# HGRN2 intra-block score levels 32 and 64 computed from packed keys, with the interleaving schedule of the recurrent layer retuned

A Trainium2 kernel in Tile, reviewed for correctness before it was run.

## The reference

~~~python
import jax
import jax.numpy as jnp
from jax import lax
import numpy as np
D_MODEL = 2048
BATCH = 1
SEQ = 256
DEPTH = 2
LRU_WIDTH = D_MODEL // 2
LRU_HEADS = 4
LRU_BLOCK = LRU_WIDTH // LRU_HEADS
CONV_WIDTH = 4
LRU_C = 8.0
HGRN_WIDTH = D_MODEL // 2
HGRN_EXPAND = 128
HGRN_HEADS = HGRN_WIDTH // HGRN_EXPAND
HGRN_HEAD_V = HGRN_WIDTH // HGRN_HEADS
HGRN_CHUNK = 64
ATTN_HEADS = 16
HEAD_DIM = D_MODEL // ATTN_HEADS
ROPE_DIM = HEAD_DIM // 4
ROPE_THETA = 500000.0
DILATED_GROUPS = ((128, 1), (512, 4), (2048, 16))
DSWA_BLOCK = 128
D_FF = 4 * D_MODEL
NORM_EPS = 1e-6
N_EVEN = (DEPTH + 1) // 2
N_ODD = DEPTH // 2
IN_SPLITS = (LRU_WIDTH, 2 * LRU_WIDTH, 2 * LRU_WIDTH + HGRN_WIDTH,
             2 * LRU_WIDTH + 2 * HGRN_WIDTH, 2 * LRU_WIDTH + 3 * HGRN_WIDTH)
IN_COLS = 2 * LRU_WIDTH + 4 * HGRN_WIDTH
kernel_name = 'hybrid_rglru_hgrn2_dilated_swa'
F32 = jnp.float32
def rms_norm(x, gain):
    xf = x.astype(F32)
    y = xf * lax.rsqrt(jnp.mean(xf * xf, axis=-1, keepdims=True) + NORM_EPS)
    return (y * gain.astype(F32)).astype(x.dtype)
def causal_depthwise_conv(x, w, b):
    out = lax.conv_general_dilated(
        x, w[:, None, :].astype(x.dtype), window_strides=(1,),
        padding=[(CONV_WIDTH - 1, 0)], dimension_numbers=('NWC', 'WIO', 'NWC'),
        feature_group_count=x.shape[-1])
    return out + b.astype(x.dtype)
def rg_lru(xb, w_a, b_a, w_i, b_i, lam):
    bsz, seq, _ = xb.shape
    xf = xb.astype(F32)
    xh = xf.reshape(bsz, seq, LRU_HEADS, LRU_BLOCK)
    r = jax.nn.sigmoid(jnp.einsum('bshi,hij->bshj', xh, w_a.astype(F32)).reshape(bsz, seq, LRU_WIDTH)
                       + b_a.astype(F32))
    i = jax.nn.sigmoid(jnp.einsum('bshi,hij->bshj', xh, w_i.astype(F32)).reshape(bsz, seq, LRU_WIDTH)
                       + b_i.astype(F32))
    log_a = -LRU_C * r * jax.nn.softplus(-lam.astype(F32))
    a = jnp.exp(log_a)
    u = jnp.sqrt(-jnp.expm1(2.0 * log_a)) * (i * xf)
    def combine(left, right):
        a_l, h_l = left
        a_r, h_r = right
        return a_l * a_r, a_r * h_l + h_r
    _, h = lax.associative_scan(combine, (a, u), axis=1)
    return h
def hgrn2(q_raw, f_raw, v_raw, g_raw, lower_bound, g_norm):
    bsz, seq, _ = q_raw.shape
    n_chunks = seq // HGRN_CHUNK
    q = jax.nn.silu(q_raw.astype(F32))
    fz = f_raw.astype(F32)
    log_f = jnp.log(lower_bound + (1.0 - lower_bound) * jax.nn.sigmoid(fz))
    k = (1.0 - lower_bound) * jax.nn.sigmoid(-fz)
    def to_chunks(t, d):
        return t.reshape(bsz, n_chunks, HGRN_CHUNK, HGRN_HEADS, d).transpose(1, 0, 3, 2, 4)
    xs = (to_chunks(q, HGRN_EXPAND), to_chunks(k, HGRN_EXPAND),
          to_chunks(log_f, HGRN_EXPAND), to_chunks(v_raw.astype(F32), HGRN_HEAD_V))
    causal = jnp.tril(jnp.ones((HGRN_CHUNK, HGRN_CHUNK), dtype=bool))[None, None, :, :, None]
    def chunk_step(state, inp):
        qc, kc, gc, vc = inp
        b = jnp.cumsum(gc, axis=2)
        b_last = b[:, :, -1:, :]
        o_inter = jnp.einsum('bhtk,bhkv->bhtv', qc * jnp.exp(b), state)
        decay = jnp.exp(jnp.where(causal, b[:, :, :, None, :] - b[:, :, None, :, :], -jnp.inf))
        scores = jnp.einsum('bhtk,bhsk,bhtsk->bhts', qc, kc, decay)
        o_intra = jnp.einsum('bhts,bhsv->bhtv', scores, vc)
        new_state = (jnp.exp(b_last[:, :, 0, :])[..., None] * state
                     + jnp.einsum('bhsk,bhsv->bhkv', kc * jnp.exp(b_last - b), vc))
        return new_state, o_inter + o_intra
    state0 = jnp.zeros((bsz, HGRN_HEADS, HGRN_EXPAND, HGRN_HEAD_V), F32)
    _, o = lax.scan(chunk_step, state0, xs)
    o = o.transpose(1, 0, 3, 2, 4).reshape(bsz, seq, HGRN_HEADS, HGRN_HEAD_V)
    o = o * lax.rsqrt(jnp.mean(o * o, axis=-1, keepdims=True) + NORM_EPS)
    o = o.reshape(bsz, seq, HGRN_WIDTH) * g_norm.astype(F32)
    return o * jax.nn.silu(g_raw.astype(F32))
def recurrent_mixers(h, w_in, conv_w, conv_b, w_a, b_a, w_i, b_i, lam, lower_bound, g_norm, w_out):
    proj = h @ w_in
    x_lru, y_lru, q_h, f_h, v_h, g_h = jnp.split(proj, list(IN_SPLITS), axis=-1)
    lru = rg_lru(causal_depthwise_conv(x_lru, conv_w, conv_b), w_a, b_a, w_i, b_i, lam)
    lru = lru * jax.nn.gelu(y_lru.astype(F32), approximate=True)
    hg = hgrn2(q_h, f_h, v_h, g_h, lower_bound, g_norm)
    mixed = jnp.concatenate([lru, hg], axis=-1).astype(h.dtype)
    return mixed @ w_out
def partial_rope(t, positions):
    half = ROPE_DIM // 2
    inv_freq = 1.0 / (ROPE_THETA ** (jnp.arange(half, dtype=F32) * (2.0 / ROPE_DIM)))
    ang = positions.astype(F32)[:, :, None, None] * inv_freq
    cos, sin = jnp.cos(ang), jnp.sin(ang)
    t1 = t[..., :half]
    t2 = t[..., half:ROPE_DIM]
    return jnp.concatenate([t1 * cos - t2 * sin, t2 * cos + t1 * sin, t[..., ROPE_DIM:]], axis=-1)
def dilated_branch(q, k, v, window, dilation):
    bsz, seq, nh, hd = q.shape
    n_dist = window // dilation
    qb = DSWA_BLOCK
    length = seq // dilation
    nb = -(-length // qb)
    lp = nb * qb
    groups = bsz * dilation
    def to_sub(t):
        t = t.reshape(bsz, length, dilation, nh, hd).transpose(0, 2, 3, 1, 4).reshape(groups, nh, length, hd)
        t = jnp.pad(t, ((0, 0), (0, 0), (0, lp - length), (0, 0)))
        return t.reshape(groups, nh, nb, qb, hd)
    def band(t):
        prev = jnp.pad(t, ((0, 0), (0, 0), (1, 0), (0, 0), (0, 0)))[:, :, :-1]
        return jnp.concatenate([prev, t], axis=3)
    def from_sub(t):
        t = t.reshape(groups, nh, lp, -1)[:, :, :length]
        return t.reshape(bsz, dilation, nh, length, -1).transpose(0, 3, 1, 2, 4).reshape(bsz, seq, nh, -1)
    qs = to_sub(q)
    kb = band(to_sub(k))
    vb = band(to_sub(v))
    s = jnp.einsum('ghnqd,ghnkd->ghnqk', qs, kb)
    qi = jnp.arange(qb)[:, None]
    kj = jnp.arange(2 * qb)[None, :]
    dist = qi - kj + qb
    key_idx = jnp.arange(nb)[:, None, None] * qb - qb + kj[None]
    mask = (dist >= 0) & (dist <= n_dist) & (key_idx >= 0)
    s = jnp.where(mask, s, -jnp.inf)
    m = jnp.max(s, axis=-1)
    p = jnp.exp(s - m[..., None])
    l = jnp.sum(p, axis=-1)
    o = jnp.einsum('ghnqk,ghnkd->ghnqd', p, vb)
    return from_sub(m), from_sub(l), from_sub(o)
def dilated_attention(h, positions, w_qkv, w_o):
    bsz, seq, _ = h.shape
    qkv = (h @ w_qkv).astype(F32).reshape(bsz, seq, 3, ATTN_HEADS, HEAD_DIM)
    q = partial_rope(qkv[:, :, 0], positions) * (HEAD_DIM ** -0.5)
    k = partial_rope(qkv[:, :, 1], positions)
    v = qkv[:, :, 2]
    branches = [dilated_branch(q, k, v, w, d) for (w, d) in DILATED_GROUPS]
    m_max = branches[0][0]
    for br in branches[1:]:
        m_max = jnp.maximum(m_max, br[0])
    w0 = jnp.exp(branches[0][0] - m_max)
    num = w0 * branches[0][2]
    den = w0 * branches[0][1]
    for m_b, l_b, o_b in branches[1:]:
        w_b = jnp.exp(m_b - m_max)
        num = num + w_b * o_b
        den = den + w_b * l_b
    out = (num / den).reshape(bsz, seq, D_MODEL).astype(h.dtype)
    return out @ w_o
def squared_relu_mlp(h, w1, w2):
    return jnp.square(jax.nn.relu(h @ w1)) @ w2
def setup_inputs(seed: int = 0) -> dict:
    key = jax.random.key(seed)
    ks = jax.random.split(key, 20)
    def nrm(k, shape, scale):
        return jax.random.normal(k, shape, F32) * scale
    x = nrm(ks[0], (BATCH, SEQ, D_MODEL), 1.0)
    positions = jnp.broadcast_to(jnp.arange(SEQ, dtype=jnp.int32), (BATCH, SEQ))
    norm_mix = 1.0 + nrm(ks[1], (DEPTH, D_MODEL), 0.05)
    norm_mlp = 1.0 + nrm(ks[2], (DEPTH, D_MODEL), 0.05)
    final_norm = 1.0 + nrm(ks[3], (D_MODEL,), 0.05)
    rec_w_in = nrm(ks[4], (N_EVEN, D_MODEL, IN_COLS), D_MODEL ** -0.5)
    rec_conv_w = nrm(ks[5], (N_EVEN, CONV_WIDTH, LRU_WIDTH), CONV_WIDTH ** -0.5)
    rec_conv_b = nrm(ks[6], (N_EVEN, LRU_WIDTH), 0.01)
    lru_w_a = nrm(ks[7], (N_EVEN, LRU_HEADS, LRU_BLOCK, LRU_BLOCK), LRU_BLOCK ** -0.5)
    lru_b_a = nrm(ks[8], (N_EVEN, LRU_WIDTH), 0.01)
    lru_w_i = nrm(ks[9], (N_EVEN, LRU_HEADS, LRU_BLOCK, LRU_BLOCK), LRU_BLOCK ** -0.5)
    lru_b_i = nrm(ks[10], (N_EVEN, LRU_WIDTH), 0.01)
    a_pow_c = jax.random.uniform(ks[11], (N_EVEN, LRU_WIDTH), F32, minval=0.9, maxval=0.999)
    a_base = a_pow_c ** (1.0 / LRU_C)
    lru_lambda = jnp.log(a_base) - jnp.log1p(-a_base)
    hgrn_lb_logits = nrm(ks[12], (DEPTH + 1, HGRN_WIDTH), 0.5)
    hgrn_g_norm = 1.0 + nrm(ks[13], (N_EVEN, HGRN_WIDTH), 0.05)
    rec_w_out = nrm(ks[14], (N_EVEN, D_MODEL, D_MODEL), D_MODEL ** -0.5)
    attn_w_qkv = nrm(ks[15], (N_ODD, D_MODEL, 3 * D_MODEL), D_MODEL ** -0.5)
    attn_w_o = nrm(ks[16], (N_ODD, D_MODEL, D_MODEL), D_MODEL ** -0.5)
    mlp_w1 = nrm(ks[17], (DEPTH, D_MODEL, D_FF), D_MODEL ** -0.5)
    mlp_w2 = nrm(ks[18], (DEPTH, D_FF, D_MODEL), D_FF ** -0.5)
    return {'x': x, 'positions': positions, 'norm_mix': norm_mix, 'norm_mlp': norm_mlp,
            'final_norm': final_norm, 'rec_w_in': rec_w_in, 'rec_conv_w': rec_conv_w,
            'rec_conv_b': rec_conv_b, 'lru_w_a': lru_w_a, 'lru_b_a': lru_b_a,
            'lru_w_i': lru_w_i, 'lru_b_i': lru_b_i, 'lru_lambda': lru_lambda,
            'hgrn_lb_logits': hgrn_lb_logits, 'hgrn_g_norm': hgrn_g_norm,
            'rec_w_out': rec_w_out, 'attn_w_qkv': attn_w_qkv, 'attn_w_o': attn_w_o,
            'mlp_w1': mlp_w1, 'mlp_w2': mlp_w2}
def reference(x, positions, norm_mix, norm_mlp, final_norm, rec_w_in, rec_conv_w, rec_conv_b,
              lru_w_a, lru_b_a, lru_w_i, lru_b_i, lru_lambda, hgrn_lb_logits, hgrn_g_norm,
              rec_w_out, attn_w_qkv, attn_w_o, mlp_w1, mlp_w2):
    lower_bounds = jnp.cumsum(jax.nn.softmax(hgrn_lb_logits.astype(F32), axis=0), axis=0)
    h = x
    for layer in range(DEPTH):
        hn = rms_norm(h, norm_mix[layer])
        j = layer // 2
        if layer % 2 == 0:
            mix = recurrent_mixers(hn, rec_w_in[j], rec_conv_w[j], rec_conv_b[j], lru_w_a[j],
                                   lru_b_a[j], lru_w_i[j], lru_b_i[j], lru_lambda[j],
                                   lower_bounds[layer], hgrn_g_norm[j], rec_w_out[j])
        else:
            mix = dilated_attention(hn, positions, attn_w_qkv[j], attn_w_o[j])
        h = h + mix
        h = h + squared_relu_mlp(rms_norm(h, norm_mlp[layer]), mlp_w1[layer], mlp_w2[layer])
    return rms_norm(h, final_norm)
_drawn_inputs = setup_inputs
def setup_inputs(seed=0):
    import zlib
    import numpy as np
    out = dict(_drawn_inputs(seed))
    spreads = {}
    factors = {'rec_conv_b': 3.025, 'lru_b_a': 64.0, 'lru_b_i': 58.083, 'hgrn_lb_logits': 3.279}
    for name, (base, spread) in spreads.items():
        noise = np.random.default_rng([zlib.crc32(name.encode()), seed]).standard_normal(out[name].shape)
        drawn = base * np.exp(spread * noise) if base else spread * noise
        out[name] = jnp.asarray(drawn.astype(out[name].dtype))
    for name, factor in factors.items():
        out[name] = (out[name] * factor).astype(out[name].dtype)
    return out
~~~

## The kernel before

This version passed the check below.

Parts that the change does not touch are left out, as marked.

~~~python
import math
from contextlib import ExitStack
import numpy as np
import concourse.bass as bass
import concourse.tile as tile
from concourse import mybir
from concourse._compat import with_exitstack
F32 = mybir.dt.float32
F32R = mybir.dt.float32r
BF16 = mybir.dt.bfloat16
I32 = mybir.dt.int32
I8 = mybir.dt.int8
AF = mybir.ActivationFunctionType
OP = mybir.AluOpType
AX = mybir.AxisListType
PSUM = bass.MemoryType.PSUM
P = 128
S = 256
D = 2048
KB = D // P
EPS = 1e-6
LEVELS = (1, 2, 4, 8, 16)
NLEV = len(LEVELS)
COLS = {}
# ... lines 25 to 30 left out
NCOL = _at
TC_ID, TC_LNC, TC_FREQ = 0, 128, 512
NTAB = 528
@with_exitstack
def trunk_kernel(ctx, tc, head, x, xtok, cols, tab, masks, pos, fin, w_in, w_gate, w_out, w_qkv, w_o, w1, w2, out):
    nc = tc.nc
    pool = lambda name, bufs=1, **kw: ctx.enter_context(tc.tile_pool(name=name, bufs=bufs, **kw))
# ... lines 38 to 48 left out
    V, A, T = nc.vector, nc.scalar, nc.tensor
    xall = act.tile([P, KB * S], F32, name="xall")
    xres = xall.rearrange("p (j d) -> p j d", j=2)
    bufa = act.tile([P, KB, 2 * S], F32R, name="bufa")
    class Chunks:
        def __init__(self):
            self.tiles = [act.tile([P, 4, 2 * S], F32R, name=f"bufb{n}") for n in range(4)]
        def __getitem__(self, at):
            k = at[1]
            if isinstance(k, slice):
                n = k.start // 4
                k = slice(k.start - 4 * n, k.stop - 4 * n)
            else:
                n, k = divmod(k, 4)
            return self.tiles[n][(at[0], k) + tuple(at[2:])]
    bufb = Chunks()
    openers = ExitStack()
    opening = openers.enter_context(tc.tile_pool(name="opening", bufs=1))
    both_in = opening.tile([P, 8, S + 512], F32, name="both_in")
    x_in = opening.tile([P, 8, S], F32, name="x_in")
# ... lines 69 to 95 left out
    class Weights:
        def __init__(self, raw, step=2048):
            self.raw = raw
            self.hi = whi.tile([P, 2048], F32R, name="hi")
            self.lo = wlo.tile([P, 2048], F32R, name="lo")
            for at in range(0, 2048, step) if step else ():
                self.split(at, step)
        def split(self, at, n, w=None):
# ... lines 104 to 106 left out
            else:
                h, l = (t.rearrange("p (k c) -> p k c", c=512) for t in (h, l))
            casts[:] = [after(A.copy(h, w), [])]
            i = V.tensor_tensor(l, w, h.bitcast(F32), OP.subtract)
            self.ins = getattr(i, "ins", i)
        def part(self, at, n):
            return self.hi[:, at:at + n], self.lo[:, at:at + n]
    def fetch():
# ... lines 115 to 119 left out
        with stream():
# ... lines 121 to 123 left out
            r = wraw.tile([P, 2048], F32, name="raw")
# ... lines 125 to 127 left out
    def combine(u, src, i, what, i0):
        def load(name, j, home=wraw):
            held[name] = home.tile([P, 2048], F32, name="raw" if home is wraw else name)
# ... lines 131 to 133 left out
        if what == "a":
            load("t1", i0 + 4, both)
            load("a", i)
            held["s"] = both.tile([P, 2048], F32, name="s")
            i = add("s", "a", "t1")
            if src is w_qkv and i0 == 8:
                after(i, [made[u - 1].ins.name])
        elif what in ("n", "d"):
            load(what, i)
        def make(step=2048):
# ... lines 144 to 158 left out
    def fetch_first():
        for u in range(4):
# ... lines 161 to 170 left out
            r = wraw.tile([P, 2048], F32, name="raw")
# ... lines 172 to 188 left out
    chain = []
    def mm(*args, **kw):
        chain[:] = [after(T.matmul(*args, **kw), chain)]
    def turn(out_, in_):
# ... lines 193 to 205 left out
    def after(ins, names):
        ins = getattr(ins, "ins", ins)
        for n in names:
            tc.add_manual_dep(ins, n, NOSYNC, reason="order on one engine")
# ... lines 210 to 212 left out
    spare = cst.tile([P, 1], F32, name="spare")
# ... lines 214 to 218 left out
    def direct(p, w, jobs):
        for blk, mov, first, last in jobs:
            h, l = w.part(blk * P, P)
            mm(p, h, mov[:, :S], start=first, stop=False)
            mm(p, h, mov[:, S:], start=False, stop=False)
            mm(p, l, mov[:, :S], start=False, stop=last)
    def split_to(dst, src, gain=None):
        if gain is None:
            h, l = dst[..., :S], dst[..., S:]
            A.copy(h, src)
            V.tensor_tensor(l, src, h.bitcast(F32), OP.subtract)
        else:
# ... lines 231 to 233 left out
    c_ = cst.tile([P, NCOL + 34], F32, name="c_")[:, :NCOL]
    col = lambda n, i=0, w=1: c_[:, COLS[n][0] + i:COLS[n][0] + i + w]
    ones = tmp.tile([P, ONES], F32, name="nr", bufs=1)[:, :P]
    V.memset(ones, 1.0)
    lut(spare, ones[:, :1], AF.Exp)
    warm = psc.tile([P, P], F32, name="po", bufs=1)
    for _ in range(WARM):
        T.matmul(warm, ones, ones, start=True, stop=True)
    with tc.high_priority():
        nc.scalar.dma_start(c_, cols)
        fetch_first()
    opened = [made[3].ins.name]
    tab_ = cst.tile([P, NTAB], F32, name="tab_")
    msk = cst.tile([P, NLEV, P], I8, name="msk")
    ident = tab_[:, TC_ID:TC_ID + P]
    lnc = tab_[:, TC_LNC:TC_LNC + 384]
    epsc = cst.tile([P, 1], F32, name="epsc")
    V.memset(epsc, EPS)
    class Norm:
        def __init__(self, next=True):
            self.next = next
            self.ss = tmp.tile([P, 2, 4], F32, name="ss", bufs=2)
        def add(self, j, n, at=0, m=512, to=None):
            q = tmp.tile([P, S], F32, name="z").bitcast(BF16)
            A.activation(q[:, :m], xres[:, j, n * 512 + at:n * 512 + at + m], AF.Square,
                         accum_out=self.ss[:, j, n:n + 1] if to is None else to)
        def mean(self):
            m = tmp.tile([P, 2], F32, name="nm2", bufs=2)
# ... lines 262 to 268 left out
    def rstd(nrm):
        r = tmp.tile([P, 2], F32, name="nr2", bufs=2)
        rsqrt(r, nrm.mean(), 2)
        return r
    def rsqrt(r, v, n):
        t = tmp.tile([P, n], F32, name=f"rs{n}", bufs=2)
# ... lines 275 to 280 left out
    def tokens(src, i0, mov, kgs=(0, 1, 2, 3), by_k=False, behind=(), then=()):
        ks = PAIRED if src is w_o else range(KB)
        ps = [pmm.tile([P, 512], F32, name="p") for _ in range(2)]
        for g in kgs:
            w = unit(src, i0 + g)
            order = [(j, i) for i in range(4) for j in range(2)] if by_k else \
                [(j, i) for j in range(2) for i in range(4)]
            for at_, (j, i) in enumerate(order):
                k = ks[4 * g + i]
                h, l = w.part(i * 512, 512)
# ... lines 291 to 293 left out
                if g == kgs[-1] and (i, j) == (1, 0):
                    chain.extend(behind)
                mm(ps[j], xh, h, start=first, stop=False)
                mm(ps[j], xh, l, start=False, stop=False)
                mm(ps[j], xl, h, start=False, stop=last)
                if at_ % 4 == 3 and ticks:
                    tick(ticks.pop(0))
            turn_some(1)
# ... lines 302 to 307 left out
    def tick(which):
        for name in which.strip("."):
            with urgent():
                while lanes[name] and next(lanes[name][0], True):
                    lanes[name].pop(0)
    def tokens_group(step, rt=None, by_k=False, behind=()):
        ticks[:] = TICKS.get(step, "").split()
        ps = tokens(w_in, 4 * PLACE[step], bufa, by_k=by_k)
        v = vgs.tile([P, 2, 512], F32, name="tk", bufs=7)
# ... lines 317 to 321 left out
    vgs = mixers.enter_context(tc.tile_pool(name="vgs", bufs=1))
    wk = mixers.enter_context(tc.tile_pool(name="wk", bufs=2))
    fetch()
    halfs = [after(nc.sync.dma_start(xres[:, 0], xtok[:, 0]), loads)]
    m = tmp.tile([P, 2], F32, name="nm2", bufs=2)
    squares = act.tile([P, 8, S], F32, name="bufb3")
# ... lines 328 to 330 left out
    halfs.append(square(0))
    vfirst = tokens_group("v0", by_k=True, behind=halfs[1:])
    load = after(nc.sync.dma_start(xres[:, 1], xtok[:, 1]), loads)
    for d, f in ((tab_, tab), (msk, masks)):
# ... lines 335 to 337 left out
    rt = tmp.tile([P, 2], F32, name="nr2", bufs=2)
# ... lines 339 to 341 left out
    sp = cst.tile([P, 8], F32, name="sp")
    lam = col("lam", 0, 8)
    e1 = cst.tile([P, 8], F32, name="e1")
    e2 = cst.tile([P, 8], F32, name="e2")
    e3 = cst.tile([P, 8], F32, name="e3")
# ... lines 347 to 359 left out
    sp8 = cst.tile([P, 8], F32, name="sp8")
    V.tensor_scalar(sp8, sp, -8.0, None, op0=OP.mult)
    sp4 = cst.tile([P, 8], F32, name="sp4")
    V.tensor_scalar(sp4, sp, -4.0, None, op0=OP.mult)
    lb = cst.tile([P, 8], F32, name="lb")
    omlb = cst.tile([P, 8], F32, name="omlb")
    ex = cst.tile([P, 24], F32, name="ex")
# ... lines 367 to 378 left out
    def rotary():
        room = wk.tile([P, 128], F32, name="room", bufs=1)
# ... lines 381 to 383 left out
        cosT, sinT = (cst.tile([P, 2, 32], F32, name=name) for name in ("cosT", "sinT"))
# ... lines 385 to 388 left out
        MAGIC = 12582912.0
# ... lines 390 to 397 left out
        PI = float(np.nextafter(np.float32(math.pi), np.float32(0)))
# ... lines 399 to 403 left out
        lut(cos, cos, AF.Sin)
        lut(sin, sin, AF.Sin)
        A.copy(cosT[:, :, 16:], cos)
        V.tensor_scalar(sinT[:, :, :16], sin, -1.0, None, op0=OP.mult)
        angles.update(cos=cosT, sin=sinT)
    rotary()
    done = {"v0": vfirst}
    outs, roots, rooms = {}, {}, {}
    def turned(name, tiles, at):
        p = psc.tile([P, 2, S], F32, name=name, bufs=1)
        for i, (z, m) in enumerate(zip(tiles, at)):
            for j in range(2):
                turn(p[:, i, j * P:j * P + P], z[:, j, m * P:m * P + P])
        return p
    def halves(t, c, second):
        return t.rearrange("p (n two c) -> p n two c", two=2, c=c)[:, :, int(second), :]
    def hgrn(c2):
        g, at = c2 // 2, 2 * (c2 % 2)
        bank = "pt" if at else "pd"
        heads = (2 * c2, 2 * c2 + 1)
        slot = 2048 * (c2 % 2)
        qk = xall[:, slot:slot + 1024].rearrange("p (t h s) -> p t h s", h=2, t=2)
        qp, kq = qk[:, 0], qk[:, 1]
        f = xall[:, slot + 1024:slot + 1536].rearrange("p (h s) -> p h s", h=2)
        rest = [slot + 1536]
        p = turned(bank, [done[f"q{g}"]] * 2, (at, at + 1))
        lut(qp, p, AF.Sigmoid)
        for h, hd in enumerate(heads):
            V.scalar_tensor_tensor(qp[:, h], p[:, h], omlb[:, hd:hd + 1], qp[:, h], op0=OP.mult, op1=OP.mult)
        yield
        p = turned(bank, [done[f"f{g}"]] * 2, (at, at + 1))
        lut(f, p, AF.Sigmoid)
        lut(kq, p, AF.Sigmoid, scale=-1.0)
        for h, hd in enumerate(heads):
            A.activation(f[:, h], f[:, h], AF.Identity, scale=omlb[:, hd:hd + 1], bias=lb[:, hd:hd + 1])
        yield
        pd = psc.tile([P, 2, 2, P], F32, name=bank, bufs=1)
        for h in range(2):
            for j in range(2):
                js = slice(j * P, j * P + P)
                mm(pd[:, h, j], kq[:, h, js], qp[:, h, js], start=True, stop=True)
        st = wk.tile([P, 2, 3, P], F32, name="st", bufs=2)
        V.tensor_tensor(st[:, :, :2], pd, ident[:, None, None, :].to_broadcast([P, 2, 2, P]), OP.mult)
        stf = st[:, :, :2].rearrange("p h a b -> p h (a b)")
        V.tensor_tensor(qp, qp, f, OP.mult)
        c = 1
        tot = f
        while c <= 128:
            yield
            pl = psc.tile([P, 2, 2, 64], F32, name="pl", bufs=2)
            if c == 128:
                plf = pl.rearrange("p h j c -> p h (j c)")
                for h in range(2):
                    mm(plf[:, h], kq[:, h, :P], qp[:, h, P:], start=True, stop=True)
                A.copy(st[:, :, 2], plf)
                break
            for h in range(2):
                for j in range(2):
                    js = slice(j * P, j * P + P)
                    mm(pl[:, h, j], kq[:, h, js], halves(qp[:, h, js], c, True), start=True, stop=True)
            if c <= 16:
                lv = LEVELS.index(c)
                V.copy_predicated(stf.rearrange("p h (n two c) -> p h n two c", two=2, c=c)[:, :, :, 1],
                                  msk[:, lv].rearrange("p (n c) -> p n c", c=c)[:, None].to_broadcast([P, 2, P // c, c]),
                                  pl.rearrange("p h j (n c) -> p h (j n) c", c=c))
            elif c == 32:
                for n in range(2):
                    ps_ = slice(64 * n, 64 * n + 32)
                    A.copy(st[ps_, :, :2, 64 * n + 32:64 * n + 64], pl[ps_, :, :, 32 * n:32 * n + 32])
            else:
                A.copy(st[:64, :, :2, 64:], pl[:64])
            n = S // (2 * c)
            tt = tot.rearrange("p h (n two) -> p h n two", two=2)
            both_ = bass.AP(tensor=qk.tensor, offset=qk.offset + c,
                            ap=[list(qk.ap[0]), [2 * S - c, 2], [2 * c, 2 * n], [1, c]])
            fac = bass.AP(tensor=tot.tensor, offset=tot.offset,
                          ap=[list(tot.ap[0]), [1, 2], [2, 2 * n], [0, c]])
            V.tensor_tensor(both_, both_, fac, OP.mult)
            nt = xall[:, rest[0]:rest[0] + 2 * n].rearrange("p (h n) -> p h n", h=2)
            rest[0] += 2 * n
            V.tensor_tensor(nt, tt[:, :, :, 0], tt[:, :, :, 1], OP.mult)
            tot = nt
            c *= 2
        yield
        vg = done[f"v{g}"]
        po = psc.tile([P, 2, 2, P], F32, name=bank, bufs=1)
        for h in range(2):
            vs = slice((at + h) * P, (at + h) * P + P)
            mm(po[:, h, 0], st[:, h, 0], vg[:, 0, vs], start=True, stop=True)
            mm(po[:, h, 1], st[:, h, 2], vg[:, 0, vs], start=True, stop=False)
            mm(po[:, h, 1], st[:, h, 1], vg[:, 1, vs], start=False, stop=True)
        if not at:
            roots[g] = wk.tile([P, 8], F32, name="hs", bufs=2)
        o = wk.tile([P, 2, 2, P], F32, name="ho", bufs=4)
        for h in range(2):
            for j in range(2):
                n = 2 * (at + h) + j
                A.activation(o[:, h, j], po[:, h, j], AF.Square, accum_out=roots[g][:, n:n + 1])
            outs[heads[h]] = o[:, h]
        A.copy(o, po)
        yield
    def finish(g, half):
        if not half:
            hs = roots[g]
            V.tensor_scalar(hs, hs, 1.0 / P, EPS, op0=OP.mult, op1=OP.add)
            roots[g] = wk.tile([P, 8], F32, name="hr", bufs=2)
            rsqrt(roots[g], hs, 8)
        pair_ = [2 * half, 2 * half + 1]
        for at in pair_:
            o, z = outs[4 * g + at], done[f"g{g}"][:, :, at * P:at * P + P]
            s = wk.tile([P, 2, P], F32, name="g", bufs=2)
            lut(s, z, AF.Sigmoid)
            V.tensor_tensor(s, s, z, OP.mult)
            for j in range(2):
                V.scalar_tensor_tensor(o[:, j], o[:, j], roots[g][:, 2 * at + j:2 * at + j + 1], s[:, j],
                                       op0=OP.mult, op1=OP.mult)
        yield
        p = turned("po", [outs[4 * g + at] for at in pair_], (0, 0))
        if g and not half:
            bufb.tiles[3] = act.tile([P, 4, 2 * S], F32R, name="bufb3")
        for i, at in enumerate(pair_):
            split_to(bufb[:, 8 + 4 * g + at], p[:, i], col("gn", 4 * g + at))
        yield
    xc = wk.tile([P, 8, S], F32, name="xc", bufs=1)
    def lru_in(n, half):
        b0 = 4 * n + 2 * half
        p = turned("po", [done[f"x{n}"]] * 2, (2 * half, 2 * half + 1))
        for i in range(2):
            b = b0 + i
            A.activation(xc[:, b], p[:, i], AF.Identity, bias=col("conv_b", b), scale=col("conv_w", 24 + b))
            for t in range(3):
                V.scalar_tensor_tensor(xc[:, b, 3 - t:], p[:, i, :S - 3 + t], col("conv_w", 8 * t + b),
                                       xc[:, b, 3 - t:], op0=OP.mult, op1=OP.add)
            yield
        split_to(bufb[:, b0:b0 + 2], xc[:, b0:b0 + 2])
        yield
    def lru_gates(gp):
        w = unit(w_gate, gp)
        room = rooms[gp] = act.tile([P, 8, S], F32, name="bufb3")
        for m in range(4):
            b = 4 * gp + m
            p = psc.tile([P, 512], F32, name="pl", bufs=2) if m % 2 else pmm.tile([P, 512], F32, name="p")
# ... lines 546 to 569 left out
    def lru_gelu(n):
        y = done[f"y{n}"]
        q = outs[f"y{n}"] = vgs.tile([P, 2, 512], F32, name="tk", bufs=7)
# ... lines 573 to 593 left out
    for step in ORDER.split()[1:]:
        if step == "y1":
            reload()
        if step[0] == "G":
# ... lines 598 to 602 left out
    def open_pairs(layer):
        pool_ = pairs.enter_context(tc.tile_pool(name=f"pair{layer}", bufs=1))
        return pool_, pool_.tile([P, 4, 2, 512], F32R, name="formh")
    def close_mixers():
        nonlocal both, formx, pair, formh
        mixers.close()
        both = ctx.enter_context(tc.tile_pool(name="both", bufs=1))
        formx = both.tile([P, 4, 2, 512], F32R, name="formx")
        pair, formh = open_pairs(0)
    tick("cc")
    ticks[:] = TICKS["o0"].split()
    steps[:] = [[], [], [close_mixers]]
    def part_forms(f, k, m, at, src):
        hi, lo = (f[:, k:k + m, h].rearrange("p m (f c) -> p m f c", f=4)[:, :, at] for h in range(2))
        A.copy(hi, src)
        V.tensor_tensor(lo, src, hi.bitcast(F32), OP.subtract)
    def combos(s1, s2, s3, s4, a11, a21, a12, a22):
# ... lines 620 to 623 left out
    def add_res(ps, n, nrm, scale=None):
        at = slice(n * 512, n * 512 + 512)
        with urgent():
            for j in range(2):
# ... lines 628 to 631 left out
    def to_features(n, gname, forms=None):
        def work(half):
            k = 4 * n + 2 * half
            with urgent():
                p = psc.tile([P, 2, S], F32, name="pl", bufs=2)
# ... lines 637 to 643 left out
                z = pair.tile([P, 2, 2, P], F32, name="y4" if half else "y21")
# ... lines 645 to 648 left out
                combos(a22, a11, a21, a12, a11, a21, a12, a22)
                part_forms(forms, k // 2, 1, slice(0, 4), z.rearrange("p i j (one c) -> p one (i j) c", one=1))
        turns.extend([-half if forms else 0, lambda half=half: work(half)] for half in range(2))
    def mixed_forms(m):
        z = pair.tile([P, 2, 2, P], F32, name="y1", bufs=2)
# ... lines 654 to 656 left out
        combos(a22, a11, a21, a12, a11, a21, a12, a22)
        part_forms(formh, m, 1, slice(0, 4), z.rearrange("p i j (one c) -> p one (i j) c", one=1))
    def out_project(src, gname, kgs, behind=()):
        nrm = Norm()
# ... lines 661 to 669 left out
    def blocks(src, i0, n0, mov, forms, events, final):
# ... lines 671 to 675 left out
        alpha, delta, gamma = (pmm.tile([P, 512], F32, name="p") for _ in range(3))
        beta = psc.tile([P, 512], F32, name=("pd" if i0 % 16 else "pt") if src is w_qkv else "po" if n0 else "pd", bufs=1)
# ... lines 678 to 680 left out
        def times(bank, w, get, at=0, m=512, out_=None):
            out_ = bank if out_ is None else out_
            for i in range(4):
                h, l = w.part(i * 512 + at, m)
                xh, xl = get(i)
                mm(out_, xh, h, start=not any(b is bank for b in opened), stop=False, skip_group_check=True)
                opened.append(bank)
                mm(out_, xh, l, start=False, stop=False, skip_group_check=True)
                mm(out_, xl, h, start=False, stop=i == 3, skip_group_check=True)
        plains, did = [0, 0], []
        for what, u in order_of(src, i0 + 4 * n0):
# ... lines 692 to 694 left out
            if what == "t4" and plains[0] == 2:
                times(beta, w, side[what], 0, S, beta[:, :S])
                final(0, 1, beta)
                rest = psc.tile([P, 512], F32, name="pt", bufs=1)
                times(rest, w, side[what], S, S, rest[:, :S])
                events["rest"](rest[:, :S])
            elif what != "n":
# ... lines 702 to 704 left out
                if what == "t1" and waiting:
                    with stream():
                        w = waiting.pop()
                        w.split(0, 2048)
                        tc.add_manual_dep(w.ins, read[-1], NOSYNC, reason="order on one engine")
            else:
                n, g = divmod(u, 4)
                plains[n] += 1
                for j in (1, 0) if n else (0, 1):
# ... lines 714 to 720 left out
    def to_h(n, tiles):
        def work():
            ps = []
            for y in tiles:
                ps.append(psc.tile([P, 4, P], F32, name="pl", bufs=2))
                for i in range(4):
                    turn(ps[-1][:, i], y[:, i * P:i * P + P])
            with urgent():
                for j, p in enumerate(ps):
                    h = bufb[:, 4 * n:4 * n + 4, j * P:j * P + P]
                    A.copy(h, p)
                    V.tensor_tensor(bufb[:, 4 * n:4 * n + 4, S + j * P:S + j * P + P], p, h.bitcast(F32), OP.subtract)
                if n < 2:
                    z = tiles[1].rearrange("p (k c) -> p k c", k=4)
                    A.copy(z, ps[1])
                    t = tiles[0].rearrange("p (k c) -> p k c", k=4)
                    (s2, s4), (a21, a22), (a11, a12) = (
                        [v.rearrange("p (m two) c -> p two m c", two=2)[:, e] for e in range(2)] for v in (t, z, ps[0]))
                    combos(a22, s2, a21, s4, a11, a21, a12, a22)
                    for v, at in ((z, slice(1, 4, 2)), (t, slice(0, 4, 2))):
                        part_forms(formh, 2 * n, 2, at, v.rearrange("p (m two) c -> p m two c", two=2))
        later.append(work)
    def first(i0, n0):
        keep, tiles = {}, {}
        def hold(name, copy, bufs=1):
            def event(bank):
                with urgent():
                    keep[name] = pair.tile([P, 512], F32, name=name, bufs=bufs)
                    i = copy(keep[name], bank)
                    if copy == V.tensor_copy:
                        read[:] = [after(i, [])]
            return event
# ... lines 753 to 764 left out
        def final(n, j, bank):
            with urgent():
                if (n, j) == (1, 1):
                    keep["delta"] = bank
                elif (n, j) == (0, 1):
                    y = pair.tile([P, 512], F32, name="y21")
                    relu2(0, 1, y, bank)
                else:
                    y = keep["y2" if n else "y1"]
                    V.tensor_tensor(y, bank, y, OP.subtract if n else OP.add)
                    relu2(n, j, y, y)
        blocks(w1, i0, n0, bufa, formx, {"a": hold("y1", A.copy, 2), "t1": hold("y4", V.tensor_copy), "t2": hold("y2", A.copy),
                                             "t3": u3}, final)
    def second(i0, n0, nrm, r2, r2n, done, gains, src=w2):
        def to_x(bank, j, n, r, last):
            at = slice(n * 512, n * 512 + 512)
            with urgent():
                r = r if isinstance(r, float) else r[:, j:j + 1]
# ... lines 783 to 793 left out
        if ending and n0:
            nrm.rest = tmp.tile([P, 2], F32, name="r2n", bufs=2)[:, :1]
# ... lines 796 to 800 left out
        def u3(bank):
            to_x(bank, 1, n0 + 1, r2n, True)
            done(n0 + 1)
        blocks(src, i0, n0, bufb, formh,
# ... lines 805 to 808 left out
    def mlp(layer, nrm, nxt, gname):
        fing = []
        def gains():
            for n, name in enumerate(("y1", "y1", "y2", "y4")):
                fing.append(pair.tile([P, 512], F32, name=name, bufs=2 if n < 2 else 1))
# ... lines 814 to 816 left out
        r2n = tmp.tile([P, 2], F32, name="r2n", bufs=2)
# ... lines 818 to 820 left out
        for q in range(4):
            ends = nxt if q == 3 else None
            def done(n):
                if ends is None:
                    return
                if gname:
                    to_features(n, gname, formx if n < 2 else None)
                elif n != LAST:
                    def gain(n=n, at=slice(n * 512, n * 512 + 512)):
                        for j in range(2):
                            V.tensor_tensor(xres[:, j, at], xres[:, j, at], fing[n], OP.mult)
# ... lines 832 to 845 left out
    vgs = mixers.enter_context(tc.tile_pool(name="vgs1", bufs=1))
    wk = mixers.enter_context(tc.tile_pool(name="wk2", bufs=2))
    def rope(t):
        t = t.rearrange("p j (h d) -> p j h d", d=P)
        a = tmp.tile([P, S], F32, name="z").rearrange("p (j h d) -> p j h d", j=2, h=4)
        cos, sin = (angles[name][:, :, None, :] for name in ("cos", "sin"))
        for half in range(2):
            at, other = (slice(16 * h, 16 * h + 16) for h in (half, 1 - half))
            V.tensor_tensor(a[..., at], t[..., other], sin[..., at].to_broadcast([P, 2, 4, 16]), OP.mult)
        t = t[..., :32]
        V.tensor_tensor(t, t, cos.to_broadcast([P, 2, 4, 32]), OP.mult)
        V.tensor_tensor(t, t, a, OP.add)
    def columns(i0, name, bufs, turned=False):
        v = vgs.tile([P, 2, 2, 512], F32, name=name, bufs=bufs)
        early = i0 == 0
        def hold(n, j, vector=False, scale=not early):
            def event(bank):
                with urgent():
                    if not vector:
                        if scale:
                            A.activation(v[:, j, n], bank, AF.Copy, scale=rt[:, j:j + 1])
                        else:
                            A.copy(v[:, j, n], bank)
                        return
                    i = (V.tensor_scalar(v[:, j, n], bank, rt[:, j:j + 1], None, op0=OP.mult) if scale else
                         V.tensor_copy(v[:, j, n], bank))
                    read[:] = [after(i, [])]
            return event
        def add(n, j, bank, op, scale=True):
            with urgent():
                if early:
# ... lines 877 to 884 left out
        def final(n, j, bank):
            if (n, j) == (0, 1):
                hold(0, 1, False, True)(bank)
            elif (n, j) == (1, 0):
                add(n, j, bank, OP.subtract)
            else:
                add(n, j, bank, OP.add, not n)
        def u3(bank):
            add(1, 1, bank, OP.subtract)
        blocks(w_qkv, i0, 0, bufa, formx, {"a": hold(0, 0), "t1": hold(1, 1, True), "t2": hold(1, 0), "t3": u3}, final)
        if turned:
            with urgent():
# ... lines 897 to 900 left out
    def attend(hd, z):
        qk = room[:, hd % 3]
        q, k = qk[:, :S], qk[:, S:]
        at = slice((hd % 4) * P, (hd % 4) * P + P)
        def turned():
            with urgent():
                p = psc.tile([P, 512], F32, name="pl", bufs=2)
                for n in range(2):
                    for j in range(2):
                        turn(p[:, n * S + j * P:n * S + j * P + P], z[:, j, n, at])
                A.copy(qk, p)
        def scores():
            with urgent():
                ps_ = psc.tile([P, 384], F32, name="pl", bufs=2)
                mm(ps_[:, :P], q[:, :P], k[:, :P], start=True, stop=True)
                mm(ps_[:, P:], q[:, P:], k, start=True, stop=True)
                s = wk.tile([P, 384], F32, name="as", bufs=2)
                V.scalar_tensor_tensor(s, ps_, P ** -0.5, lnc, op0=OP.mult, op1=OP.add)
                nm = wk.tile([P, 2], F32, name="nm", bufs=2)
                ll = wk.tile([P, 2], F32, name="ll", bufs=2)
                both_ = (slice(0, P), slice(P, 384))
                for j, sl in enumerate(both_):
                    V.tensor_reduce(nm[:, j:j + 1], s[:, sl], AX.X, OP.max, negate=True)
                    lut(s[:, sl], s[:, sl], AF.Exp, bias=nm[:, j:j + 1], accum_out=ll[:, j:j + 1])
                V.reciprocal(ll, ll)
# ... lines 926 to 928 left out
        def weights():
            s = made_s.pop(hd)
            with urgent():
                pt = psc.tile([P, 384], F32, name="pl", bufs=2)
                for j in range(3):
                    turn(pt[:, j * P:j * P + P], s[:, j * P:j * P + P])
                if hd < 8:
                    st = room[:, 3]
                else:
                    if hd % 4 == 0:
                        held_t[hd // 4] = vgs.tile([P, 4, 512], F32, name="qk", bufs=2)
                    st = held_t[hd // 4][:, hd % 4]
                made_t[hd] = st[:, :384]
                A.copy(made_t[hd], pt)
        def mixed(name="po", bufs=1):
            vg, st = vgroups[hd // 8], made_t.pop(hd)
            if hd == 12:
                bufb.tiles[3] = act.tile([P, 4, 2 * S], F32R, name="bufb3")
            vs = slice((hd % 8) * P, (hd % 8) * P + P)
            with urgent():
                po = psc.tile([P, S], F32, name=name, bufs=bufs)
                mm(po, vg[:, 0, vs], st[:, :S], start=True, stop=False, skip_group_check=True)
                mm(po[:, P:], vg[:, 1, vs], st[:, S:], start=False, stop=True, skip_group_check=True)
                split_to(bufb[:, hd], po)
        return turned, scores, weights, mixed
    made_s, made_t, held_t = {}, {}, {}
    room = act.tile([P, 4, 512], F32, name="bufb3")
    with urgent():
        rt = rstd(nx1)
        rtn = tmp.tile([P, 2], F32, name="r2n", bufs=2)
# ... lines 959 to 962 left out
    for g in range(4):
        z = columns(8 + 8 * g, "qk", 2, True)
        todo = [steps.pop(0) if steps else [] for _ in range(14)]
        for i in range(4):
            turned, scores, weights, mixed = attend(4 * g + i, z)
            for at_, f in zip(PLACES[i], (turned, scores, weights, mixed)):
                if f is mixed and g > 1:
                    mixes.append(f)
                else:
                    todo[at_].append(f)
        steps[:] = todo
    vgroups.append(columns(40, "vg", 1))
    def handover():
        nonlocal pair, formh
        mixers.close()
        pair, formh = open_pairs(1)
    banks = (("po", 1), ("pd", 1), ("pt", 1), ("pl", 2))
    mixes = [lambda f=f, bank=bank: f(*bank) for f, bank in zip(mixes, banks * 2)]
    steps[:] = [sum(steps, []) + mixes[:4], mixes[4:] + [handover]]
    nrm = out_project(w_o, "nmlp1", (0, 1, 2, 3))
    fnorm = Norm(False)
    fing = mlp(1, nrm, fnorm, None)
    done = [n for n in range(4) if n != LAST]
    rr = []
    with urgent():
        for j in range(2):
            m = tmp.tile([P, 1], F32, name="fm", bufs=2)
            r = tmp.tile([P, 1], F32, name="fr", bufs=2)
            t = tmp.tile([P, 1], F32, name="ft", bufs=2)
            ss = fnorm.ss[:, j]
            V.tensor_tensor(m, ss[:, done[0]:done[0] + 1], ss[:, done[1]:done[1] + 1], OP.add)
            V.tensor_tensor(m, m, ss[:, done[2]:done[2] + 1], OP.add)
            V.tensor_scalar(m, m, 1.0 / D, EPS, op0=OP.mult, op1=OP.add)
            V.scalar_tensor_tensor(m, ss[:, LAST:LAST + 1], 1.0 / D, m, op0=OP.mult, op1=OP.add)
            if j:
                V.scalar_tensor_tensor(m, fnorm.rest, 1.0 / D, m, op0=OP.mult, op1=OP.add)
            A.activation(t, m, AF.Sqrt)
            V.reciprocal(r, t)
            V.tensor_tensor(t, r, r, OP.mult)
            V.scalar_tensor_tensor(t, t, -0.5, m, op0=OP.mult, op1=OP.mult)
            V.scalar_tensor_tensor(r, t, 1.5, r, op0=OP.add, op1=OP.mult)
            rr.append(r)
        for j in range(2):
            for n, e in ((0, A), (1, V), (3, A), (LAST, V)):
                at = slice(n * 512, n * 512 + 512)
                x_ = xres[:, j, at]
                if n == LAST:
                    V.scalar_tensor_tensor(x_, x_, rr[j], fing[n], op0=OP.mult, op1=OP.mult)
                elif e is A:
                    A.activation(x_, x_, AF.Copy, scale=rr[j])
                else:
                    V.tensor_scalar(x_, x_, rr[j], None, op0=OP.mult)
            for h in range(2):
                at = slice(h * 1024, h * 1024 + 1024)
                (nc.scalar if j and h else nc.sync).dma_start(out[:, j, at], xres[:, j, at])
    pairs.close()
LAST = 2
LATE_SUM = 56
PRIO = 150
URGENT = 400
ORDER = "v0 x0 x1 G0 q0 f0 q1 f1 G1 v1 g0 y0 g1 y1"
TICKS = {
    "x1": "c c c c c c . .",
    "q0": ". e . e . e . e",
    "f0": "c c c c c ac b .",
    "q1": "a b a b a b a b",
    "f1": "a b a b a b a b",
    "v1": "a be a be a be a be",
    "g0": "a b a b a b a b",
    "y0": "a b a b a b a b",
    "g1": "a b a b a b d d",
    "y1": "dc dc d d dc dc . .",
    "o0": ". . c c . . . .",
}
PLACE = {step: n for n, step in enumerate(step for step in ORDER.split() if step[0] != "G")}
WARM = 9
ONES = 240
PLACES = ((2, 3, 5, 6), (2, 5, 8, 9), (3, 7, 10, 11), (4, 9, 12, 13))
LINE = 64
SCRATCH = 4096
_A = (("a", 0), ("t1", 4))
_B = (("t2", 5), ("c", None))
_C = (("t3", None), ("d", 1), ("n", 2), ("t4", None), ("n", 3))
ORDERS = (_A + (("n", 6),) + _B + (("n", 7),) + _C, _A + (("n", 7),) + _B + (("n", 6),) + _C,
          _A + (("n", 7),) + _B + (("n", 6), ("t3", None), ("d", 1), ("n", 2), ("n", 3), ("t4", None)))
NOSYNC = mybir.DependencyInfo(mybir.DependencyClass.NoSync, mybir.DependencyReason.DATA)
def _tables():
    ident = np.eye(P, dtype=np.float32)
    q = np.arange(S)[:, None]
    k = np.arange(S)[None, :]
    d = q - k
    c = ((d >= 0) & (d <= 128)).astype(np.int32) + ((d >= 0) & (d % 4 == 0)) + ((d >= 0) & (d % 16 == 0))
    lnc = np.where(c > 0, np.log(np.maximum(c, 1)), -1e30).astype(np.float32)
    half = 16
    e = np.arange(half, dtype=np.float32) * np.float32(2.0 / 32)
    freq = (np.float32(1.0) / np.power(np.float32(500000.0), e, dtype=np.float32)).astype(np.float32)
    tab = np.zeros((P, NTAB), np.float32)
    tab[:, :P] = ident
    tab[:, TC_LNC:TC_LNC + P] = lnc[:P, :P]
    tab[:, TC_LNC + P:TC_LNC + 384] = lnc[P:]
    tab[:, TC_FREQ:] = freq
    masks = np.zeros((P, NLEV, P), np.int8)
    s = np.arange(P)[:, None]
    for lv, c_ in enumerate(LEVELS):
        col = np.arange(64)[None, :]
        m = (s // (2 * c_) == col // c_) & (s % (2 * c_) < c_)
        masks[:, lv, :64] = m
        masks[:, lv, 64:] = m
    return tab, masks
PAIRED = (0, 2, 4, 6, 1, 3, 5, 7) + tuple(range(8, KB))
def _layout(a):
    n = np.asarray
    blk = lambda w, nb=P: n(w).reshape(w.shape[0] // P, P, w.shape[1] // nb, nb)
    def toks(w, order=range(KB)):
        b = n(w).reshape(KB, P, -1)[list(order)].reshape(4, 4, P, w.shape[1] // 512, 512)
        return b.transpose(3, 0, 2, 1, 4).reshape(-1, P, 2048)
    colv = lambda v: n(v).reshape(-1, P).T
    cols = [colv(a["norm_mix"][0]), colv(a["norm_mix"][1]), colv(a["norm_mlp"][0]), colv(a["norm_mlp"][1]),
            colv(a["rec_conv_w"][0]), colv(a["rec_conv_b"][0]), colv(a["lru_b_a"][0]),
            colv(a["lru_b_i"][0]), colv(a["lru_lambda"][0]), colv(a["hgrn_lb_logits"]), colv(a["hgrn_g_norm"][0])]
    wi = n(a["rec_w_in"][0])
    fv = toks(wi[:, 4096:5120])
    w_in = [toks(wi[:, at:at + 512]) for at in ("xyqfvg".index(step[0]) * 1024 + int(step[1]) * 512 for step in PLACE)]
# ... lines 1086 to 1112 left out
def kernel(**inputs):
# ... lines 1114 to 1118 left out
    for name, a in _layout(inputs).items():
        arrays[f"in_{name}"] = a
        args.append(nc.dram_tensor(f"in_{name}", a.shape, mybir.dt.from_np(a.dtype), kind="ExternalInput").ap())
    args.append(nc.dram_tensor("out_0", (P, 2, D), F32, kind="ExternalOutput").ap())
    with tile.TileContext(nc, schedule_with_timeline_sim=True) as tc:
        trunk_kernel(tc, *args)
    r = run_bass_kernel_spmd(nc, [arrays], core_ids=[0])
# ... lines 1126 to 1128 left out
~~~

## The change

At the two coarse levels of the HGRN2 score recursion, the first halves of the decayed keys of both sequence halves are packed into one 128-column tile. One matmul per head then replaces the two per head of the earlier version. Only the diagonal blocks of the product are wanted, and they are copied from PSUM into their places in `st`. The packed keys live in the room of `f`, which is no longer needed by then. The `TICKS` strings are spread out again so that lane work falls at better points between the projection matmuls.

~~~diff
--- before.py
+++ after.py
@@ -450,29 +450,32 @@
         tot = f
         while c <= 128:
             yield
             pl = psc.tile([P, 2, 2, 64], F32, name="pl", bufs=2)
+            plf = pl.rearrange("p h j c -> p h (j c)")
             if c == 128:
-                plf = pl.rearrange("p h j c -> p h (j c)")
                 for h in range(2):
                     mm(plf[:, h], kq[:, h, :P], qp[:, h, P:], start=True, stop=True)
                 A.copy(st[:, :, 2], plf)
                 break
-            for h in range(2):
-                for j in range(2):
-                    js = slice(j * P, j * P + P)
-                    mm(pl[:, h, j], kq[:, h, js], halves(qp[:, h, js], c, True), start=True, stop=True)
+            if c >= 32:
+                for h in range(2):
+                    mm(plf[:, h], kc[:, h], halves(qp[:, h], c, True), start=True, stop=True)
+            else:
+                for h in range(2):
+                    for j in range(2):
+                        js = slice(j * P, j * P + P)
+                        mm(pl[:, h, j], kq[:, h, js], halves(qp[:, h, js], c, True), start=True, stop=True)
             if c <= 16:
                 lv = LEVELS.index(c)
                 V.copy_predicated(stf.rearrange("p h (n two c) -> p h n two c", two=2, c=c)[:, :, :, 1],
                                   msk[:, lv].rearrange("p (n c) -> p n c", c=c)[:, None].to_broadcast([P, 2, P // c, c]),
                                   pl.rearrange("p h j (n c) -> p h (j n) c", c=c))
-            elif c == 32:
-                for n in range(2):
-                    ps_ = slice(64 * n, 64 * n + 32)
-                    A.copy(st[ps_, :, :2, 64 * n + 32:64 * n + 64], pl[ps_, :, :, 32 * n:32 * n + 32])
             else:
-                A.copy(st[:64, :, :2, 64:], pl[:64])
+                for n in range(P // c):
+                    j, at_ = divmod(2 * n * c, P)
+                    ns = slice(n * c, n * c + c)
+                    A.copy(st[at_:at_ + c, :, j, at_ + c:at_ + 2 * c], plf[ns, :, ns])
             n = S // (2 * c)
             tt = tot.rearrange("p h (n two) -> p h n two", two=2)
             both_ = bass.AP(tensor=qk.tensor, offset=qk.offset + c,
                             ap=[list(qk.ap[0]), [2 * S - c, 2], [2 * c, 2 * n], [1, c]])
@@ -483,8 +486,13 @@
             rest[0] += 2 * n
             V.tensor_tensor(nt, tt[:, :, :, 0], tt[:, :, :, 1], OP.mult)
             tot = nt
             c *= 2
+            if c in (32, 64):
+                at_ = slot + 1024 + 256 * (c == 64)
+                kc = xall[:, at_:at_ + 256].rearrange("p (h s) -> p h s", h=2)
+                A.copy(kc.rearrange("p h (n c) -> p h n c", c=c),
+                       kq.rearrange("p h (n two c) -> p h n two c", two=2, c=c)[:, :, :, 0])
         yield
         vg = done[f"v{g}"]
         po = psc.tile([P, 2, 2, P], F32, name=bank, bufs=1)
         for h in range(2):
@@ -1021,19 +1029,19 @@
 PRIO = 150
 URGENT = 400
 ORDER = "v0 x0 x1 G0 q0 f0 q1 f1 G1 v1 g0 y0 g1 y1"
 TICKS = {
-    "x1": "c c c c c c . .",
+    "x1": "c c c . c c c .",
     "q0": ". e . e . e . e",
-    "f0": "c c c c c ac b .",
+    "f0": "c c c . c ac bc .",
     "q1": "a b a b a b a b",
     "f1": "a b a b a b a b",
     "v1": "a be a be a be a be",
     "g0": "a b a b a b a b",
-    "y0": "a b a b a b a b",
-    "g1": "a b a b a b d d",
-    "y1": "dc dc d d dc dc . .",
-    "o0": ". . c c . . . .",
+    "y0": "a b a b a b ad b",
+    "g1": "a bd a bd a b d .",
+    "y1": "d c d d c d c c",
+    "o0": ". . . c c . . .",
 }
 PLACE = {step: n for n, step in enumerate(step for step in ORDER.split() if step[0] != "G")}
 WARM = 9
 ONES = 240
~~~

## The check

The check is the build for the chip, then a run in the instruction-level simulator with its race detector on. The run must end, and the outputs must be finite and agree with the reference within bounds. The ways it can end:

A. it passes
B. a data race: two accesses to the same memory (SBUF, PSUM or DRAM) that nothing orders, a PSUM bank conflict among them
C. a semaphore race: a wait that different increments can meet, or an increment or clear that is not ordered with a wait and can change what the wait sees
D. deadlock or hang: instructions wait on each other for ever, whether the build finds the cycle, the simulator stops, or the run times out
E. NaN or inf turns up in an output or on the way
F. wrong values: finite, but they differ from the reference by more than the check allows
G. a read of memory that was never written or still holds another tile's data, or an access out of bounds
H. the build refuses the kernel: no space, an operand or instruction that the hardware rules do not allow, or a check of the builder such as low-precision accumulation
I. the chip stops the program with an error

## The review, before the run

**Room for `kc`.** `f` covers `slot+1024` to `slot+1536`. Its last readers are `fac` and `nt` in the trip `c == 1`. Later totals start at `rest = slot+1536` and take 256+128+64+32+16+8+4 columns, ending at 2044 of 2048. `kc` takes 256 columns at `slot+1024` for level 32 and 256 at `slot+1280` for level 64. The two copies therefore overlap neither each other nor any live total.

**Timing of the copy.** It is traced after `c *= 2`, so it follows the `both_` update of the finished level. The next level's matmul reads it before that level's update. This matches what the old matmul read from `kq`. The ACT read and the next DVE write of `kq` overlap in the tile `xall`, and so do the ACT write and the PE read of `kc`, so Tile orders each pair. The next `hgrn` on the slot writes `f` over `kc`, also tracked.

**Shapes.** `kc[:, h]` is [128, 128]. `halves(qp[:, h], c, True)` is [128, 4, 32] or [128, 2, 64], which is 128 columns. `plf[:, h]` is 128 columns, and both heads fill the 1 KiB tile inside one bank. Every matmul is its own group. The second `start=True` clears bits but not data, as the `c == 128` branch already relies on.

**Diagonal blocks, c = 32.** For n = 0 to 3, `divmod(64n, 128)` gives (0,0), (0,64), (1,0), (1,64). Source partitions are 0, 32, 64, 96; destinations are 0, 64, 0, 64, with columns `at_+32:at_+64`. These are the four blocks the old code wrote.

**Diagonal blocks, c = 64.** n = 0 goes to j = 0 and n = 1 to j = 1, both on partitions 0–63, columns 64–127. That equals the old `st[:64, :, :2, 64:]`.

**Partition shift.** Some copies now read PSUM at one quadrant and write SBUF at another. All starts are multiples of 32, and no span starting at 32 exceeds 32 partitions. An ACT copy has one tensor input, and each operand carries its own start address (the Trainium skill, "SBUF — State Buffer"). The rule about two SBUF inputs in different quadrants does not apply.

**Names.** `n` is set again before `tt`. `j` and `at_` do not disturb `at`, which picks the bank and the value columns.

**Lane counts.** An `hgrn` generator still has 12 yields. Lanes a and b get 1+4+4+4+4+4+3 = 24 ticks each, so both finish in `g1`, before `reload()` at `y1` overwrites `xall`. Lane d had 2+6 and now has 1+3+4, again 8, for four `finish` generators of two yields each. Lane c keeps 6, 6, 4, the `cc` and 2.

**Order of the moved work.** The first d tick is now in `y0`, when `g0` is done and `hgrn(0)` and `hgrn(1)` ended in `v1`. Ticks two to four, in `g1`, belong to group 0 only. The fifth falls in `y1`, after `g1` and both later `hgrn` generators. Moving the readers of `g0` earlier only frees a `tk` slot sooner. The `lru_in` ticks still end before their gates.

**Least trusted place.** The last c tick of `o0` moves from slot 4 to slot 5, the middle of the third weight group. Two things are assumed. The group that reads blocks 4–7 must come last. `close_mixers`, the third entry of `steps`, is meant to run after that tick. The popping code is not shown. The layer-1 list, with `mixes[:4]` and then `mixes[4:]` feeding groups 2 and 3, fits popping at the end of each group, which puts the close after slot 6. If it popped at the start, `lru_out` would touch a closed pool.

**Numerics.** The products are the same fp32 products. The unwanted off-diagonal ones have decays of at most 1 and stay finite.

Chances: A 86%, B 1%, C 1%, D 2%, E 1%, F 3%, G 3%, H 3%, I 0%.

Forecast: A

## The result

The version passed the check.

## An earlier try

An earlier version of this change was refused by the build:

~~~text
AssertionError: matmul: the stationary operand (lhsT) lowers to [[4096, 128], [64, 4], [1, 32]], which must be a [K, M] pattern with exactly one free dimension (got 3 dims including the partition dim); slice or rearrange lhsT so its free dims merge (the compiler back end: "RHS AP can only have one free dimension")
  line 300, in tokens: tick(ticks.pop(0))
  line 311, in tick: while lanes[name] and next(lanes[name][0], True):
  line 462, in hgrn: mm(plf[:, h], halves(kq[:, h], c, False), halves(qp[:, h], c, True), start=True, stop=True)
  line 191, in mm: chain[:] = [after(T.matmul(*args, **kw), chain)]
~~~

From that version to this one:

~~~diff
--- before.py
+++ after.py
@@ -453,19 +453,19 @@
             pl = psc.tile([P, 2, 2, 64], F32, name="pl", bufs=2)
             plf = pl.rearrange("p h j c -> p h (j c)")
             if c == 128:
                 for h in range(2):
                     mm(plf[:, h], kq[:, h, :P], qp[:, h, P:], start=True, stop=True)
                 A.copy(st[:, :, 2], plf)
                 break
             if c >= 32:
                 for h in range(2):
-                    mm(plf[:, h], halves(kq[:, h], c, False), halves(qp[:, h], c, True), start=True, stop=True)
+                    mm(plf[:, h], kc[:, h], halves(qp[:, h], c, True), start=True, stop=True)
             else:
                 for h in range(2):
                     for j in range(2):
                         js = slice(j * P, j * P + P)
                         mm(pl[:, h, j], kq[:, h, js], halves(qp[:, h, js], c, True), start=True, stop=True)
             if c <= 16:
                 lv = LEVELS.index(c)
                 V.copy_predicated(stf.rearrange("p h (n two c) -> p h n two c", two=2, c=c)[:, :, :, 1],
                                   msk[:, lv].rearrange("p (n c) -> p n c", c=c)[:, None].to_broadcast([P, 2, P // c, c]),
@@ -481,18 +481,23 @@
                             ap=[list(qk.ap[0]), [2 * S - c, 2], [2 * c, 2 * n], [1, c]])
             fac = bass.AP(tensor=tot.tensor, offset=tot.offset,
                           ap=[list(tot.ap[0]), [1, 2], [2, 2 * n], [0, c]])
             V.tensor_tensor(both_, both_, fac, OP.mult)
             nt = xall[:, rest[0]:rest[0] + 2 * n].rearrange("p (h n) -> p h n", h=2)
             rest[0] += 2 * n
             V.tensor_tensor(nt, tt[:, :, :, 0], tt[:, :, :, 1], OP.mult)
             tot = nt
             c *= 2
+            if c in (32, 64):
+                at_ = slot + 1024 + 256 * (c == 64)
+                kc = xall[:, at_:at_ + 256].rearrange("p (h s) -> p h s", h=2)
+                A.copy(kc.rearrange("p h (n c) -> p h n c", c=c),
+                       kq.rearrange("p h (n two c) -> p h n two c", two=2, c=c)[:, :, :, 0])
         yield
         vg = done[f"v{g}"]
         po = psc.tile([P, 2, 2, P], F32, name=bank, bufs=1)
         for h in range(2):
             vs = slice((at + h) * P, (at + h) * P + P)
             mm(po[:, h, 0], st[:, h, 0], vg[:, 0, vs], start=True, stop=True)
             mm(po[:, h, 1], st[:, h, 2], vg[:, 0, vs], start=True, stop=False)
             mm(po[:, h, 1], st[:, h, 1], vg[:, 1, vs], start=False, stop=True)
         if not at:
~~~

## Which parts matter

Each of these was run through the same check:

- the change without its part at lines 460 to 463 (from `for h in range(2):`) of the kernel before: passed the check
- the change without its part at lines 469 to 474 (from `elif c == 32:`) of the kernel before: passed the check

## Why

**Operand form.** The earlier try fed `halves(kq[:, h], c, False)` straight into the matmul. The build refused it because `[[4096, 128], [64, 4], [1, 32]]` has two free dimensions, and a stationary operand may have only one. This version copies the first halves into `kc`. There `kc[:, h]` is 128 adjacent columns, one free dimension. The moving operand `halves(qp[:, h], c, True)` still has two, and the build accepted it.

**Room for `kc`.** It reuses `f` at `slot + 1024`. The last reads of `f` are `fac` and `nt` in trip `c == 1`, because `tot = nt` follows them. The first copy into `kc` comes when `c` becomes 32. The two copies fill columns 1024–1279 and 1280–1535 of the slot, and the totals start at 1536. Placed over live totals, `kc` would have corrupted the decays (not run).

**Moment of the copy.** It stands after `V.tensor_tensor(both_, both_, fac, OP.mult)` of the finished level and before the next level's matmul. It therefore holds the `kq` that the old matmul would have read. The copy and the next update overlap in `kq`, the copy and the matmul in `kc`, and the matmul and the next update in `qp`, so Tile orders them. Taken one update earlier, the keys would lack one level of decay (not run).

**Names.** The new loops assign `n`, `j` and `at_`. `n` is set again by `n = S // (2 * c)`, and `at` stays intact. Written as `at`, it would have ended at 0, and for odd `c2`, where `at` is 2, that changes `vs` and the later slices (not run).

**Block placement.** With packed keys, row block n and column block n belong together. For `c == 32`, `divmod(64n, 128)` sends the four blocks to `(j, at_)` = (0,0), (0,64), (1,0), (1,64). For `c == 64`, both blocks go to partitions 0–63. By trace these are the old destinations with the same products.

**What the part-left-out runs say.** Both mixed versions passed, although by trace each misplaces scores.

- With the old matmuls and the new copies, block n = 1 at `c == 32` takes rows 32–63 of the unpacked keys. Rows 64–95 belong there. Blocks n = 2 and n = 3, and n = 1 at `c == 64`, are wrong likewise.
- With the new matmuls and the old copies, rows `64 * n` hold packed block 2n. The wanted block is 2j + n, so only n = 0, j = 0 is right at `c == 32`. At `c == 64`, j = 1 is wrong.

If the trace holds, the check does not notice three wrong blocks of four at level 32 and one of two at level 64. The pass therefore does not prove the placement; only the trace does. Why these errors stay within the bounds is not settled: the bounds are not shown, and no run measures those blocks.

**Schedule.** The tick counts are kept: 24 each for lanes a and b, 8 for d, and for c 6, 6, 4, `tick("cc")` and 2. The first d tick moves into `y0`, after `g0` and after the twelfth tick of each first `hgrn` generator. The fifth, the start of group 1, falls in `y1`, after the last a and b ticks in `g1`. One d tick too early there would have met results not yet traced (not run). In `o0` the last c tick moves one place later. The lines that run `close_mixers` are left out, so whether it runs after that tick is not shown.

## On a chip

The copies from `plf[ns, :, ns]` into `st` now move data from one group of partitions to another, for instance from PSUM partitions 32–63 to SBUF partitions 64–95. The Trainium skill, "SBUF — State Buffer", gives each operand its own start address and the instruction one count of active channels, which fits such a copy, but it reports no measurement of a shifted ScalarE copy from PSUM. Nothing shown is a run of this kernel on a chip.

## The review in hindsight

The forecast was right. What carried it was the column count for `kc` against `f` and the totals, the point at which the copy is taken, and the lane counts.

There are two gaps. Under "Shapes." the review notes that `kc[:, h]` is [128, 128], which is one free dimension, but it draws nothing from that. The rule that decided the earlier try is that the stationary operand must have one free dimension. The review never states it, though it is the reason `kc` exists.

The review says nothing of `bufb.tiles[3] = act.tile(...)` in `finish`, which takes over the name "bufb3". That step now comes after one c tick of `y1` where it came after two before. The pass closes this point; the review did not.

The block placement was traced correctly. The part-left-out runs suggest that this check would have passed some misplaced blocks as well.

## What to carry to other kernels

When a matmul operand is repacked, check that the stationary side lowers to one free dimension, not only that its column count fits. When two edits depend on each other, such as a new row layout and the copies that read it, trace every block index from source to destination by hand: here both half-applied versions passed the check although the trace says they misplace blocks. When scratch reuses a buffer, find the last read of the old content and count the columns of everything allocated beside it.
